# A change to a kernel

A Trainium2 kernel in Tile for eight cores. Each change is traced through the code before it is run; then its result is given, and at the end why.

## The inputs

From the reference program:

~~~python
D_MODEL = 2048
BATCH = 1
SEQ = 512
DEPTH = 1
D_A = D_MODEL // 2
HEAD_SIZE = 64
N_HEADS_A = D_A // HEAD_SIZE
LORA_W = 64
LORA_A = 64
D_B = D_MODEL // 2
CONV_GROUPS = 16
CONV_WIDTH = 3
N_BRANCH = 2
RMS_EPS = 1e-6
GN_EPS = 64e-5
COLS_A = 3 * D_A + LORA_W + LORA_A
OFF_ZA = COLS_A
OFF_B = OFF_ZA + D_A
OFF_GATE = OFF_B + 4 * D_B
N_IN = OFF_GATE + N_BRANCH * D_MODEL
kernel_name = "hybrid_rwkv7_shortconv_gated_merge"
_drawn_inputs = setup_float32
def setup_float32(seed: int = 0) -> dict:
    key = jax.random.key(0)
    ks = jax.random.split(key, 24)
    L, D = DEPTH, D_MODEL
    nrm = lambda k, s, sc: jax.random.normal(k, s, jnp.float32) * sc
    return {
        "x": nrm(ks[0], (BATCH, SEQ, D), 1.0),
        "c": nrm(ks[1], (BATCH, D), 1.0),
        "ada_w": nrm(ks[2], (L, D, 3 * D), 0.5 * D ** -0.5),
        "ada_b": nrm(ks[3], (L, 3 * D), 0.01),
        "pre_gain": 1.0 + nrm(ks[4], (L, D), 0.05),
        "post_gain": 1.0 + nrm(ks[5], (L, D), 0.05),
        "w_in": nrm(ks[6], (L, D, N_IN), D ** -0.5),
        "mu_shift": jax.random.uniform(ks[7], (L, COLS_A), jnp.float32),
        "w0": nrm(ks[8], (L, D_A), 1.0),
        "w2": nrm(ks[9], (L, LORA_W, D_A), 0.5 * LORA_W ** -0.5),
        "a0": nrm(ks[10], (L, D_A), 0.5),
        "a2": nrm(ks[11], (L, LORA_A, D_A), 0.5 * LORA_A ** -0.5),
        "k_k": 0.85 + nrm(ks[12], (L, D_A), 0.05),
        "k_a": 1.0 + nrm(ks[13], (L, D_A), 0.05),
        "r_k": nrm(ks[14], (L, N_HEADS_A, HEAD_SIZE), 0.1),
        "lnx_gain": 1.0 + nrm(ks[15], (L, D_A), 0.05),
        "lnx_bias": nrm(ks[16], (L, D_A), 0.01),
        "conv_w": nrm(ks[17], (L, CONV_WIDTH, D_B), CONV_WIDTH ** -0.5),
        "p_a": nrm(ks[18], (L, D_A, D), D_A ** -0.5),
        "p_b": nrm(ks[19], (L, D_B, D), D_B ** -0.5),
        "w_out": nrm(ks[20], (L, D, D), D ** -0.5),
    }
def setup_float32(seed=0):
    import zlib
    import numpy as np
    out = dict(_drawn_inputs(seed))
    spreads = {}
    factors = {'ada_b': 4.421,
     'post_gain': 3.69,
     'w2': 3.985,
     'k_k': 36.959,
     'k_a': 4.656,
     'lnx_gain': 6.495,
     'lnx_bias': 51.062}
    for name, (base, spread) in spreads.items():
        noise = np.random.default_rng([zlib.crc32(name.encode()), seed]).standard_normal(out[name].shape)
        drawn = base * np.exp(spread * noise) if base else spread * noise
        out[name] = __import__('jax').numpy.asarray(drawn.astype(out[name].dtype))
    for name, factor in factors.items():
        out[name] = (out[name] * factor).astype(out[name].dtype)
    return out
def setup_inputs():
    return {k: jnp.asarray(v).astype(jnp.bfloat16) for k, v in setup_float32(0).items()}
~~~

## The kernel

This version passes the check below.

~~~python
import concourse.bass as bass
from concourse import mybir
BF = mybir.dt.bfloat16
F32 = mybir.dt.float32
ALU = mybir.AluOpType
ACT = mybir.ActivationFunctionType
AX = mybir.AxisListType
KAP = 0.6065306597126334
ALL = ("core_a", "core_b", "hbm")
G = [list(range(8))]
def input_shard_spec():
    s1 = (None, ALL)
    return {
        "x": (None, None, ALL),
        "pre_gain": s1, "post_gain": s1,
        "w0": s1, "a0": s1, "k_k": s1, "k_a": s1,
        "lnx_gain": s1, "lnx_bias": s1,
        "r_k": (None, ALL, None),
        "w2": (None, None, ALL), "a2": (None, None, ALL),
        "conv_w": (None, None, ALL),
        "p_a": (None, None, ALL), "p_b": (None, None, ALL), "w_out": (None, None, ALL),
    }
def kernel(tc, ins, outs):
    nc = tc.nc
    out = outs[0]
    V, S, P, T = nc.vector, nc.scalar, nc.gpsimd, nc.tensor
    pid = nc.sync.partition_id()
    pidv = nc.vector.partition_id()
    with tc.sbuf_pool(name="sb", bufs=1) as sb, \
         tc.sbuf_pool(name="rf", bufs=11) as rf, \
         tc.sbuf_pool(name="rb", bufs=7) as rb, \
         tc.sbuf_pool(name="cj", bufs=4) as cj, \
         tc.psum_pool(name="pj", bufs=3) as pj, \
         tc.psum_pool(name="sc", bufs=4) as sc, \
         tc.psum_pool(name="sm", bufs=1) as sm, \
         tc.sbuf_pool(name="mr", bufs=2) as mr:
        def t_(shape, dt, name):
            return sb.tile(shape, dt, name=name)
        def f_(name):
            return rf.tile([128, 512], F32, name=name, tag="rf")
        def b_(name):
            return rb.tile([128, 512], BF, name=name, tag="rb")
        TAGS = {"P1": "ta", "P8": "ta", "N4t": "ta", "X3": "ta", "T1": "tb", "T4": "tb", "X1": "tb",
                "T2": "tc", "TD": "tc", "X2": "tc", "P2": "td", "NN": "td", "P4": "te", "N2": "te"}
        def c_(shape, dt, name):
            return cj.tile(shape, dt, name=name, tag=TAGS.get(name[:-1], name[:-1]))
        def pjt():
            return pj.tile([128, 512], F32, name="pjt")
        def sct(shape):
            return sc.tile(shape, F32, name="sct")
        def smt(shape):
            return sm.tile(shape, F32, name="smt")
        def after(a, b):
            tc.add_manual_dep(a.ins, b.ins.name, mybir.DependencyInfo(mybir.DependencyClass.NoSync, mybir.DependencyReason.SCHED_ONLY), reason="queue order")
            return a
        SY = nc.sync
        wv = ins["w_in"].rearrange("l (ko p) n -> p (l ko) n", p=128)
        av = ins["ada_w"].rearrange("l (ko p) n -> p (l ko) n", p=128)
        mu, ab = ins["mu_shift"], ins["ada_b"]
        crow = t_([16, 128], BF, "crow")
        arow = t_([10, 128], BF, "arow")
        prow = t_([14, 128], BF, "prow")
        xs = t_([128, 4, 256], BF, "xs")
        ada = sb.tile([128, 2, 16, 256], BF, name="ada", tag="big1")
        l2 = t_([128, 128], BF, "l2")
        S.dma_start(out=xs[:], in_=ins["x"].rearrange("b (j p) d -> p (b j) d", p=128))
        SY.dma_start(out=crow[:], in_=ins["c"].rearrange("b (k p) -> (b k) p", p=128))
        def adal(q, k0, k1):
            return SY.dma_start(out=ada[:, q, k0:k1], in_=av[:, k0:k1, bass.ds(pid * 256 + q * 2048, 256)])
        adal(1, 0, 8)
        adal(0, 0, 8)
        for q in range(3):
            SY.dma_start(out=arow[4 + 2 * q:6 + 2 * q, :], in_=ab[:, bass.ds(pid * 256 + q * 2048, 256)].rearrange("l (i p) -> (l i) p", p=128))
        SY.dma_start(out=arow[0:2, :], in_=ins["pre_gain"].rearrange("l (i p) -> (l i) p", p=128))
        SY.dma_start(out=arow[2:4, :], in_=ins["post_gain"].rearrange("l (i p) -> (l i) p", p=128))
        SY.dma_start(out=prow[7:10, :], in_=mu[:, 0:3072].rearrange("l (s c) -> (l s) c", s=3)[:, bass.ds(pid * 128, 128)])
        warm = t_([128, 1], F32, "warm")
        V.memset(warm[:], 0.0)
        S.activation(warm[:], warm[:], ACT.Tanh)
        W = {}
        gate = [None]
        wlk = sb.tile([128, 4, 16, 128], BF, name="wlk", tag="big3")
        def gated(d):
            if gate[0] is not None:
                tc.add_manual_dep(d.ins, gate[0].ins.name, mybir.DependencyInfo(mybir.DependencyClass.Sync, mybir.DependencyReason.DATA), reason="after gather")
        def ld(o, i):
            gated(SY.dma_start(out=o, in_=i))
        def wload(name, off, n, dst=None, dyn=True):
            W[name] = t_([128, 16, n], BF, "w_" + name) if dst is None else dst
            for kh in range(2):
                ks = slice(kh * 8, kh * 8 + 8)
                ld(W[name][:, ks, :], wv[:, ks, bass.ds(pid * n + off, n)] if dyn else wv[:, ks, off:off + n])
        mhalf = t_([128, 8], F32, "mhalf")
        P.memset(mhalf[:], -0.5)
        def rpow(o, i):
            return P.tensor_tensor(out=o, in0=i, in1=mhalf[:, 0:i.shape[-1]], op=ALU.pow)
        tab = t_([128, 8], F32, "tab")
        V.memset(tab[:], 1.0)
        V.memset(tab[:, 0:1], 0.0)
        ones = t_([128, 128], BF, "ones")
        V.memset(ones[:], 1.0)
        def sel(o, i, pat, op, base, cm):
            P.affine_select(out=o, in_=i, pattern=pat, compare_op=op, fill=0.0, base=base, channel_multiplier=cm)
        ident = t_([128, 128], BF, "ident")
        sel(ident[:], ones[:], [[-1, 128]], ALU.is_equal, 0, 1)
        for i, n in enumerate(["w0", "a0", "k_k", "k_a"]):
            P.dma_start(out=prow[i:i + 1, :], in_=ins[n][:, :])
        P.dma_start(out=prow[4:5, :], in_=ins["r_k"].rearrange("l h n -> l (h n)"))
        one5 = t_([128, 512], BF, "one5")
        V.memset(one5[:], 1.0)
        par = t_([128, 64], F32, "par")
        pr = lambda i: par[:, i:i + 1]
        pp = smt([128, 16])
        T.matmul(pp[:], lhsT=crow[:], rhs=ident[0:16, 0:16], start=True, stop=True)
        cth = t_([128, 16], F32, "cth")
        S.activation(cth[:], pp[:], ACT.Tanh, scale=0.5)
        chalf = t_([128, 16], F32, "chalf")
        V.tensor_scalar(out=chalf[:], in0=pp[:], scalar1=0.5, scalar2=None, op0=ALU.mult)
        cact = t_([128, 16], BF, "cact")
        V.scalar_tensor_tensor(out=cact[:], in0=cth[:], scalar=1.0, in1=chalf[:], op0=ALU.add, op1=ALU.mult)
        mU = t_([128, 2, 256], BF, "mU")
        sel(mU[:, 1, 0:128], ones[:], [[1, 128]], ALU.is_gt, 0, -1)
        sel(mU[:, 1, 128:256], ones[:], [[1, 128]], ALU.is_ge, 0, -1)
        mL = t_([128, 128], BF, "mL")
        sel(mL[:], ones[:], [[-1, 128]], ALU.is_gt, 0, 1)
        def blockmask(o, i, b):
            n = 128 // b
            sel(o, i, [[-b, n], [0, b]], ALU.is_ge, 0, 1)
            sel(o, o, [[b, n], [0, b]], ALU.is_ge, b - 1, -1)
        b16 = t_([128, 8, 16], BF, "b16")
        blockmask(b16[:], ones[:].rearrange("p (n b) -> p n b", b=16), 16)
        b16f = b16[:].rearrange("p n b -> p (n b)")
        b64 = t_([128, 2, 64], BF, "b64")
        blockmask(b64[:], ones[:].rearrange("p (n b) -> p n b", b=64), 64)
        b64f = b64[:].rearrange("p n b -> p (n b)")
        class Gather:
            def __init__(self, dsts):
                self.dsts = dsts
                self.cm = tc.collective(replica_groups=G, shared_outs=dsts, sems=len(dsts))
                self.cc = self.cm.__enter__()
                self.n = 0
            def __call__(self, dst, src):
                cc, sem = self.cc, self.cc.sems[self.n]
                self.n += 1
                inc = cc.remote_dma_broadcast_einops(dst, src, remote_sem=sem, repeat="R p f -> S p R f")
                cc.wait_inc(sem, inc, acquire=[dst])
                if self.n == len(self.dsts):
                    self.cm.__exit__(None, None, None)
        def ss_finish(g, tag):
            n = g.shape[-1]
            tot = t_([128, n], F32, "sst" + tag)
            V.tensor_reduce(out=tot[:], in_=g[:].rearrange("p r f -> p f r"), axis=AX.X, op=ALU.add)
            last = V.tensor_scalar(out=tot[:], in0=tot[:], scalar1=1.0 / 2048, scalar2=1e-6, op0=ALU.mult, op1=ALU.add)
            rs = t_([128, n], F32, "ssr" + tag)
            return rs, last, rpow(rs[:], tot[:])
        ssx = t_([128, 4], F32, "ssx")
        junk = t_([128, 256], BF, "junk")
        for j in (0, 2):
            S.activation(junk[:], xs[:, j], ACT.Square, accum_out=ssx[:, j:j + 1])
        junk2 = t_([128, 256], BF, "junk2")
        for j in (1, 3):
            gate[0] = V.scalar_tensor_tensor(out=junk2[:], in0=xs[:, j], scalar=1.0, in1=xs[:, j], op0=ALU.mult, op1=ALU.mult, accum_out=ssx[:, j:j + 1])
        for q, k0, k1 in ((1, 8, 16), (0, 8, 14), (0, 14, 16)):
            gated(adal(q, k0, k1))
        wload("l", 3072, 128, wlk[:, 0], False)
        hflat = sb.tile([128, 8200], BF, name="hT", tag="big2")
        hT = [hflat[:, 8 + 4096 * i:8 + 4096 * i + 4096].rearrange("p (r t) -> p r t", r=8) for i in range(2)]
        hTp = [hflat[:, 7 + 4096 * i:7 + 4096 * i + 4096].rearrange("p (r t) -> p r t", r=8) for i in range(2)]
        P.memset(hflat[:, 0:8], 0.0)
        ssg = t_([128, 8, 4], F32, "ssgx")
        lg = t_([128, 8, 64], BF, "lg")
        ag = Gather([ssg[:], hT[0], hT[1], lg[:]])
        ag(ssg[:], ssx[:])
        rsx, epsx, powx = ss_finish(ssg, "x")
        dg = t_([128, 4, 128], BF, "dg")
        for j in range(4):
            V.tensor_scalar(out=dg[:, j], in0=ident[:], scalar1=rsx[:, j:j + 1], scalar2=None, op0=ALU.mult)
        pp1 = smt([128, 10])
        T.matmul(pp1[:], lhsT=arow[:], rhs=ident[0:10, 0:10], start=True, stop=True)
        apar = t_([128, 10], F32, "apar")
        V.tensor_copy(apar[:], pp1[:])
        xps = [pj.tile([128, 2, 256], F32, name="pjt") for _ in range(2)]
        for j in range(4):
            for i in range(2):
                lastx = T.matmul(xps[j // 2][:, i, (j % 2) * 128:(j % 2) * 128 + 128], lhsT=xs[:, j, i * 128:(i + 1) * 128], rhs=dg[:, j], start=True, stop=True)
        mod = smt([128, 4])
        first = True
        for q, k0, k1 in ((1, 0, 8), (0, 0, 8), (1, 8, 16), (0, 8, 14), (0, 14, 16)):
                for i in range(2):
                    for k in range(k0, k1):
                        c = 2 * q + i
                        T.matmul(mod[:, c:c + 1], lhsT=ada[:, q, k, i * 128:(i + 1) * 128], rhs=cact[:, k:k + 1],
                                 start=first, stop=(k == 15), skip_group_check=True)
                        first = False
        modb = t_([128, 4], F32, "modb")
        after(V.tensor_add(modb[:], mod[:], apar[:, 4:8]), epsx)
        V.scalar_tensor_tensor(out=modb[:, 2:4], in0=modb[:, 2:4], scalar=1.0, in1=apar[:, 0:2], op0=ALU.add, op1=ALU.mult)
        hm = sb.tile([128, 2, 512], BF, name="hm", tag="hmm")
        for i in range(2):
            S.activation(hm[:, i, 0:256], xps[0][:, i], ACT.Identity, scale=modb[:, 2 + i:3 + i], bias=modb[:, i:i + 1])
            gate[0] = V.tensor_scalar(out=hm[:, i, 256:512], in0=xps[1][:, i], scalar1=modb[:, 2 + i:3 + i], scalar2=modb[:, i:i + 1], op0=ALU.mult, op1=ALU.add)
        for i in range(2):
            ag(hT[i], hm[:, i])
        wload("k", 1024, 128, wlk[:, 1])
        P.dma_start(out=prow[5:6, :], in_=ins["lnx_gain"][:, :])
        P.dma_start(out=prow[6:7, :], in_=ins["lnx_bias"][:, :])
        P.dma_start(out=prow[10:11, :], in_=mu[:, 3072:3200])
        P.dma_start(out=prow[11:14, :], in_=ins["conv_w"].rearrange("l w c -> (l w) c"))
        P.dma_start(out=l2[0:64, :], in_=ins["w2"].rearrange("l k c -> (l k) c"))
        P.dma_start(out=l2[64:128, :], in_=ins["a2"].rearrange("l k c -> (l k) c"))
        after(P.tensor_mul(mU[:, 0, 0:128], mU[:, 1, 0:128], b16f), powx)
        P.tensor_copy(mU[:, 0, 128:256], mU[:, 1, 128:256])
        mL2 = t_([128, 2, 128], BF, "mL2")
        P.tensor_mul(mL2[:, 0], mL[:], b16f)
        P.tensor_sub(mL2[:, 1], mL[:], mL2[:, 0])
        b2 = t_([128, 2], BF, "b2")
        P.tensor_copy(b2[:], b64[:, :, 0])
        b2f = t_([128, 2], F32, "b2f")
        P.tensor_copy(b2f[:], b64[:, :, 0])
        pp2 = smt([128, 14])
        after(T.matmul(pp2[:], lhsT=prow[:], rhs=ident[0:14, 0:14], start=True, stop=True), lastx)
        par = t_([128, 14], F32, "par")
        after(V.tensor_copy(par[:], pp2[:]), gate[0])
        pr = lambda i: par[:, i:i + 1]
        dv = t_([128, 12], F32, "dv")
        V.tensor_scalar(out=dv[:, 0:4], in0=par[:, 7:11], scalar1=-1.0, scalar2=1.0, op0=ALU.mult, op1=ALU.add)
        V.tensor_scalar(out=dv[:, 4:6], in0=par[:, 0:2], scalar1=0.5, scalar2=None, op0=ALU.mult)
        V.tensor_scalar(out=dv[:, 6:7], in0=pr(3), scalar1=0.5, scalar2=None, op0=ALU.mult)
        V.tensor_scalar(out=dv[:, 7:8], in0=pr(3), scalar1=-0.5, scalar2=1.0, op0=ALU.mult, op1=ALU.add)
        V.tensor_scalar(out=dv[:, 8:11], in0=par[:, 4:7], scalar1=0.25, scalar2=None, op0=ALU.mult)
        rkm = t_([128, 128], BF, "rkm")
        V.tensor_scalar(out=rkm[:], in0=b64f, scalar1=dv[:, 8:9], scalar2=None, op0=ALU.mult)
        def proj(name, c0=0, t0=0, n=512, behind=None):
            ps = pj.tile([128, n], F32, name="pjt")
            q = 0
            for i in range(2):
                for r in range(8):
                    mm_ = T.matmul(ps[:], lhsT=W[name][:, 2 * r + i, c0:c0 + 128], rhs=hT[i][:, r, t0:t0 + n], start=(q == 0), stop=(q == 15))
                    if q == 0 and behind is not None:
                        after(mm_, behind)
                    q += 1
            return ps
        def shifted(name, mi, ps=None, new=f_):
            if ps is None:
                ps = proj(name)
            tmp = f_("tmp_" + name)
            S.activation(tmp[:], ps[:], ACT.Identity, scale=dv[:, mi:mi + 1])
            o = new("sh_" + name)
            V.tensor_copy(o[:, 0:1], tmp[:, 0:1])
            V.scalar_tensor_tensor(out=o[:, 1:512], in0=ps[:, 0:511], scalar=pr(7 + mi), in1=tmp[:, 1:512], op0=ALU.mult, op1=ALU.add)
            return o
        r4 = lambda ap: ap.rearrange("p (j t) -> p j t", j=4)
        hl = sb.tile([128, 1040], BF, name="hl", tag="xr")[:].rearrange("p (i r t) -> p i r t", i=2, r=8)
        for i in range(2):
            V.tensor_scalar(out=hl[:, i, :, 0:1], in0=hTp[i][:, :, bass.ds(pidv * 64, 1)], scalar1=tab[:, bass.ds(pidv, 1)], scalar2=None, op0=ALU.mult)
            V.tensor_copy(hl[:, i, :, 1:65], hT[i][:, :, bass.ds(pidv * 64, 64)])
        psl = smt([128, 65])
        def keep_clock(n, behind):
            ps = sct([128, 512])
            for _ in range(n):
                behind = after(T.matmul(ps[:], lhsT=ident[:], rhs=xs[:, 0:2], start=True, stop=True), behind)
            return behind
        for i in range(2):
            if i:
                keep_clock(7, lastl)
            for r in range(8):
                lastl = T.matmul(psl[:], lhsT=W["l"][:, 2 * r + i, :], rhs=hl[:, i, r], start=(i + r == 0), stop=(i + r == 8))
        ltm = t_([128, 64], F32, "ltm")
        S.activation(ltm[:], psl[:, 1:65], ACT.Identity, scale=dv[:, 3:4])
        lmy = t_([128, 64], BF, "lmy")
        V.scalar_tensor_tensor(out=lmy[:], in0=psl[:, 0:64], scalar=pr(10), in1=ltm[:], op0=ALU.mult, op1=ALU.add)
        gate[0] = S.activation(lmy[0:64], lmy[0:64], ACT.Tanh)
        wload("r", 0, 128, wlk[:, 2])
        wload("v", 2048, 128, wlk[:, 3])
        OB = 4224
        wload("cg", OB + 1024, 128)
        wload("hb", OB + 2048, 128)
        wload("zb", OB + 3072, 128)
        wload("bg", OB, 128)
        wload("za", 3200, 128)
        adg = sb.tile([128, 16, 256], BF, name="adg", tag="w2")
        ld(adg[:], av[:, :, bass.ds(pid * 256 + 4096, 256)])
        wload("gb", 8320 + 2048, 256)
        wload("ga", 8320, 256)
        pb_w = t_([128, 8, 256], BF, "pb_w")
        ld(pb_w[:], ins["p_b"].rearrange("l (k p) n -> p (l k) n", p=128))
        pa_w = t_([128, 8, 256], BF, "pa_w")
        ld(pa_w[:], ins["p_a"].rearrange("l (k p) n -> p (l k) n", p=128))
        wo = sb.tile([128, 16, 256], BF, name="wo", tag="w2")
        ld(wo[:], ins["w_out"].rearrange("l (k p) n -> p (l k) n", p=128))
        ag(lg[:], lmy[:])
        lgf = lg[:].rearrange("p r t -> p (r t)")
        psz = sct([128, 512])
        lastl = keep_clock(4, lastl)
        after(T.matmul(psz[:], lhsT=l2[0:64], rhs=lgf[0:64], start=True, stop=True), lastl)
        thw = f_("thw")
        S.activation(thw[:], psz[:], ACT.Tanh, scale=0.5, bias=dv[:, 4:5])
        psa = sct([128, 512])
        lasta = T.matmul(psa[:], lhsT=l2[64:128], rhs=lgf[64:128], start=True, stop=True)
        tha = f_("tha")
        S.activation(tha[:], psa[:], ACT.Tanh, scale=0.5, bias=dv[:, 5:6])
        E = t_([128, 513], F32, "E")
        P.memset(E[:, 0:1], 0.0)
        V.tensor_tensor_scan(out=E[:, 1:513], data0=thw[:], data1=one5[:], initial=0.0, op0=ALU.add, op1=ALU.add)
        mid = E[:, 64:513:128]
        midb = mid.unsqueeze(2).to_broadcast([128, 4, 128])
        Fm = f_("Fm")
        V.tensor_tensor(out=r4(Fm[:]), in0=r4(E[:, 1:513]), in1=midb, op=ALU.subtract)
        Fp = f_("Fp")
        P.tensor_tensor(out=r4(Fp[:]), in0=r4(E[:, 0:512]), in1=midb, op=ALU.subtract)
        xneg = f_("xneg")
        S.activation(xneg[:], Fm[:], ACT.Exp, scale=KAP / 2)
        xprv = f_("xprv")
        S.activation(xprv[:], Fp[:], ACT.Exp, scale=-KAP / 2)
        xpos = f_("xpos")
        S.activation(xpos[:], Fm[:], ACT.Exp, scale=-KAP / 2)
        dl = t_([128, 4], F32, "dl")
        V.tensor_sub(dl[:, 0:3], E[:, 192:513:128], E[:, 64:448:128])
        S.activation(dl[:, 0:3], dl[:, 0:3], ACT.Exp, scale=-KAP / 2)
        psk = proj("k", behind=lasta)
        kx = shifted("k", 1, psk)
        ksq = b_("ksq")
        S.activation(ksq[:], kx[:], ACT.Square, scale=pr(2))
        kr = f_("kr")
        S.activation(kr[:], kx[:], ACT.Identity, scale=pr(2))
        pn = smt([128, 4, 2])
        for j in range(4):
            T.matmul(pn[:, j], lhsT=ksq[:, j * 128:(j + 1) * 128], rhs=b2[:], start=True, stop=True)
        rn8 = t_([128, 8], F32, "rn8")
        V.tensor_scalar(out=rn8[:], in0=pn[:].rearrange("p a b -> p (a b)"), scalar1=1e-24, scalar2=None, op0=ALU.max)
        rnb = t_([128, 8], BF, "rnb")
        rpow(rnb[:], rn8[:])
        rnx = b_("rnx")
        V.tensor_copy(rnx[:].rearrange("p (a c) -> p a c", c=64), rnb[:].unsqueeze(2).to_broadcast([128, 8, 64]))
        rn = sct([128, 512])
        for j in range(4):
            T.matmul(rn[:, j * 128:(j + 1) * 128], lhsT=rnx[:, j * 128:(j + 1) * 128], rhs=ident[:], start=True, stop=True)
        kk = f_("kk")
        V.tensor_mul(kk[:], kr[:], rn[:])
        AR = t_([128, 4, 2, 128], BF, "AR")
        V.scalar_tensor_tensor(out=AR[:, :, 0, :], in0=r4(kk[:]), scalar=-0.5, in1=r4(xprv[:]), op0=ALU.mult, op1=ALU.mult)
        bb = f_("bb")
        V.scalar_tensor_tensor(out=bb[:], in0=tha[:], scalar=1.0, in1=kk[:], op0=ALU.add, op1=ALU.mult)
        Bc = b_("Bc")
        V.tensor_mul(Bc[:], bb[:], xneg[:])
        fac = f_("fac")
        S.activation(fac[:], tha[:], ACT.Identity, scale=dv[:, 6:7], bias=dv[:, 7:8])
        k2 = f_("k2")
        V.tensor_mul(k2[:], kx[:], fac[:])
        Kc = b_("Kc")
        V.tensor_mul(Kc[:], k2[:], xneg[:])
        Bp = t_([128, 4, 2, 128], BF, "Bp")
        Kp = t_([128, 4, 2, 128], BF, "Kp")
        for h in range(2):
            S.activation(Bp[:, :, h, :], r4(Bc[:]), ACT.Identity, scale=b2f[:, h:h + 1])
            S.activation(Kp[:, :, h, :], r4(Kc[:]), ACT.Identity, scale=b2f[:, h:h + 1])
        rx = shifted("r", 0)
        V.tensor_mul(AR[:, :, 1, :], r4(rx[:]), r4(xpos[:]))
        vb = shifted("v", 2, None, b_)
        rkb = b_("rkb")
        P.tensor_mul(rkb[:], rx[:], k2[:])
        pbn = smt([128, 512])
        T.matmul(pbn[:], lhsT=rkm[:], rhs=rkb[:], start=True, stop=True)
        bonT = t_([128, 512], BF, "bonT")
        V.tensor_tensor(out=bonT[:], in0=pbn[:], in1=vb[:], op=ALU.mult)
        ident2 = ident[:].unsqueeze(1).to_broadcast([128, 2, 128])
        Xq = {}
        def scan_tile(j):
            n = lambda s: s + str(j)
            js = slice(j * 128, (j + 1) * 128)
            X0 = c_([128, 2, 128], BF, n("X0"))
            tk = t_([128, 3, 128], BF, n("tk"))
            pt = sct([128, 4, 128])
            T.matmul(pt[:, 0], lhsT=AR[:, j, 0, :], rhs=ident[:], start=True, stop=True)
            T.matmul(pt[:, 1], lhsT=Bc[:, js], rhs=ident[:], start=True, stop=True)
            T.matmul(pt[:, 2], lhsT=Kc[:, js], rhs=ident[:], start=True, stop=True)
            T.matmul(pt[:, 3], lhsT=vb[:, js], rhs=ident[:], start=True, stop=True)
            S.copy(tk[:], pt[:, 1:4])
            S.copy(X0[:, :, 0:64], pt[:, 0].rearrange("p (h c) -> p h c", h=2))
            yield
            MX = t_([128, 2, 2, 256], BF, n("MX"))
            MB, MK = MX[:, :, 0], MX[:, :, 1]
            ARj = AR[:, j].rearrange("p a t -> p (a t)")
            for h in range(2):
                pm = sct([128, 2, 256])
                T.matmul(pm[:, 0], lhsT=Bp[:, j, h], rhs=ARj, start=True, stop=True)
                T.matmul(pm[:, 1], lhsT=Kp[:, j, h], rhs=ARj, start=True, stop=True)
                V.tensor_tensor(out=MX[:, h], in0=pm[:], in1=mU[:], op=ALU.mult)
            yield
            PM = c_([128, 2, 2, 128], BF, n("PM"))
            p3 = sct([128, 1, 2, 128])
            T.matmul(p3[:].rearrange("p a h t -> p (a h t)"), lhsT=AR[:, j, 0, :], rhs=Bp[:, j].rearrange("p h t -> p (h t)"), start=True, stop=True)
            V.tensor_tensor(out=PM[:], in0=p3[:].to_broadcast([128, 2, 2, 128]), in1=mL2[:].unsqueeze(2).to_broadcast([128, 2, 2, 128]), op=ALU.mult)
            P1, Mo = PM[:, 0], PM[:, 1]
            P1t = MB[:, :, 0:128]
            yield
            p4 = sct([128, 2, 64])
            for h in range(2):
                T.matmul(p4[:, h], lhsT=MK[:, h, 0:128], rhs=tk[:, 2, 64 * h:64 * h + 64], start=True, stop=True)
            S.copy(X0[:, :, 64:128], p4[:])
            yield
            T1 = c_([128, 2, 128], BF, n("T1"))
            V.tensor_tensor(out=T1[:], in0=P1t, in1=ident2, op=ALU.add)
            def square(Pn, Pt, nm, eng):
                ps = sct([128, 2, 2, 128])
                for h in range(2):
                    T.matmul(ps[:, 0, h], lhsT=Pt[:, h], rhs=Pn[:, h], start=True, stop=True)
                    T.matmul(ps[:, 1, h], lhsT=Pn[:, h], rhs=Pt[:, h], start=True, stop=True)
                o = c_([128, 2, 2, 128], BF, n(nm))
                (S.copy if eng == 0 else V.tensor_copy)(o[:], ps[:])
                return o[:, 0], o[:, 1]
            def one(L, R, nm, eng, addT=None):
                ps = sct([128, 2, R.shape[-1]])
                for h in range(2):
                    T.matmul(ps[:, h], lhsT=L[:, h], rhs=R[:, h], start=True, stop=True)
                o = c_([128, 2, R.shape[-1]], BF, n(nm))
                if addT is not None:
                    V.tensor_tensor(out=o[:], in0=ps[:], in1=addT, op=ALU.add)
                else:
                    (S.copy if eng == 0 else V.tensor_copy)(o[:], ps[:])
                return o[:]
            P2, P2t = square(P1, P1t, "P2", 0)
            yield
            P4, P4t = square(P2, P2t, "P4", 0)
            yield
            T2 = one(P2, T1[:], "T2", 1, T1[:])
            yield
            P8 = one(P4t, P4, "P8", 0)
            yield
            T4 = one(P4, T2, "T4", 1, T2)
            yield
            TD = one(P8, T4, "TD", 1, T4)
            yield
            ps = sct([128, 2, 2, 128])
            for h in range(2):
                T.matmul(ps[:, 0, h], lhsT=TD[:, h], rhs=Mo[:, h], start=True, stop=True)
                T.matmul(ps[:, 1, h], lhsT=Mo[:, h], rhs=TD[:, h], start=True, stop=True)
            NN = c_([128, 2, 2, 128], BF, n("NN"))
            S.copy(NN[:], ps[:])
            N1, N1t = NN[:, 0], NN[:, 1]
            yield
            N2, N2t = square(N1, N1t, "N2", 0)
            yield
            N4t = one(N2, N2t, "N4t", 0)
            yield
            X1 = one(TD, X0[:], "X1", 1)
            yield
            X2 = one(N4t, X1, "X2", 1, X1)
            yield
            X3 = one(N2t, X2, "X3", 1, X2)
            yield
            ps = sct([128, 2, 128])
            for h in range(2):
                T.matmul(ps[:, h], lhsT=N1t[:, h], rhs=X3[:, h], start=True, stop=True)
            Xf = t_([128, 2, 2, 64], BF, n("Xf"))
            V.tensor_tensor(out=Xf[:].rearrange("p a h c -> p h a c"), in0=ps[:].rearrange("p h (a c) -> p h a c", a=2), in1=X3.rearrange("p h (a c) -> p h a c", a=2), op=ALU.add)
            yield
            pg = sct([128, 128])
            T.matmul(pg[:], lhsT=Xf[:, 0].rearrange("p h c -> p (h c)"), rhs=tk[:, 0], start=True, stop=True)
            Gt = t_([128, 128], BF, n("Gt"))
            V.tensor_tensor(out=Gt[:], in0=pg[:], in1=b64f, op=ALU.mult)
            yield
            pq = sct([128, 128])
            for h in range(2):
                T.matmul(pq[64 * h:64 * h + 64], lhsT=Xf[:, 0, h], rhs=MB[:, h, 128:256], start=True, stop=True)
            Qt = t_([128, 128], BF, n("Qt"))
            V.tensor_tensor(out=Qt[:], in0=pq[:], in1=AR[:, j, 1, :], op=ALU.add)
            Xq[j] = (Xf, Gt, Qt, MB, MK, tk)
        gens = [scan_tile(j) for j in range(4)]
        live = list(gens)
        while live:
            for g in list(live):
                try:
                    next(g)
                except StopIteration:
                    live.remove(g)
        yt = []
        Sm = None
        for j in range(4):
            Xf, Gt, Qt, MB, MK, tk = Xq[j]
            py = sct([128, 128])
            for h in range(2):
                hs = slice(64 * h, 64 * h + 64)
                T.matmul(py[:, hs], lhsT=MK[:, h, 128:256], rhs=tk[:, 2, hs], start=(h == 0), stop=False, skip_group_check=True)
                T.matmul(py[:, hs], lhsT=MB[:, h, 128:256], rhs=Xf[:, 1, h], start=False, stop=(j == 0 and h == 1), skip_group_check=True)
            if j > 0:
                T.matmul(py[:], lhsT=Qt[:], rhs=Sm[:], start=False, stop=True, skip_group_check=True)
            st6 = c_([128, 2, 6], F32, "st%d" % j)
            mv = t_([128, 2, 2], F32, "mv%d" % j)
            for h in range(2):
                V.bn_stats(out=st6[:, h], in_=py[:, 64 * h:64 * h + 64])
                V.bn_aggr(out=mv[:, h], in_=st6[:, h])
            V.tensor_scalar(out=mv[:, :, 1], in0=mv[:, :, 1], scalar1=64e-5, scalar2=None, op0=ALU.add)
            rv = t_([128, 2], F32, "rv%d" % j)
            rpow(rv[:], mv[:, :, 1])
            yn = t_([128, 128], BF, "yn%d" % j)
            nm = t_([128, 2], F32, "nm%d" % j)
            V.scalar_tensor_tensor(out=nm[:], in0=mv[:, :, 0], scalar=-1.0, in1=rv[:], op0=ALU.mult, op1=ALU.mult)
            for h in range(2):
                hs = slice(64 * h, 64 * h + 64)
                S.activation(yn[:, hs], py[:, hs], ACT.Identity, scale=rv[:, h:h + 1], bias=nm[:, h:h + 1])
            yt.append(yn)
            if j < 3:
                pS = sct([128, 128])
                T.matmul(pS[:], lhsT=tk[:, 0], rhs=Xf[:, 1].rearrange("p h c -> p (h c)"), start=True, stop=False)
                T.matmul(pS[:], lhsT=tk[:, 1], rhs=tk[:, 2], start=False, stop=(j == 0))
                if j > 0:
                    T.matmul(pS[:], lhsT=ident[:], rhs=Sm[:], start=False, stop=False)
                    T.matmul(pS[:], lhsT=Gt[:], rhs=Sm[:], start=False, stop=True)
                Sm = t_([128, 128], BF, "Sm%d" % j)
                V.scalar_tensor_tensor(out=Sm[:], in0=pS[:], scalar=dl[:, j:j + 1], in1=b64f, op0=ALU.mult, op1=ALU.mult)
        PIECES = [(0, 256), (256, 128), (384, 128)]
        u = t_([128, 514], F32, "u")
        P.memset(u[:, 0:2], 0.0)
        ygt = sb.tile([128, 8, 1024], BF, name="ygt", tag="big1")
        mgt = sb.tile([128, 8, 1024], BF, name="mgt", tag="big3")
        mmt = sb.tile([128, 1024], BF, name="mmt", tag="hmm")
        os_ = t_([128, 4, 256], F32, "os")
        sso = t_([128, 4], F32, "sso")
        def silu2(name, t0, n):
            ps = proj(name, 0, t0, n)
            th = f_("th_" + name)
            S.activation(th[:, 0:n], ps[:], ACT.Tanh, scale=0.5)
            o = b_("si_" + name)
            V.scalar_tensor_tensor(out=o[:, 0:n], in0=th[:, 0:n], scalar=1.0, in1=ps[:], op0=ALU.add, op1=ALU.mult)
            return o
        gp = t_([128, 256], F32, "gp")
        def gate_row():
            pgt = smt([128, 2])
            for i in range(2):
                for k in range(16):
                    T.matmul(pgt[:, i:i + 1], lhsT=adg[:, k, i * 128:(i + 1) * 128], rhs=cact[:, k:k + 1], start=(i + k == 0), stop=(k == 15), skip_group_check=True)
            gch = t_([128, 2], F32, "gch")
            V.tensor_add(gch[:], pgt[:], apar[:, 8:10])
            V.tensor_mul(gch[:], gch[:], apar[:, 2:4])
            gd = t_([128, 2, 128], BF, "gd")
            for i in range(2):
                V.tensor_scalar(out=gd[:, i], in0=ident[:], scalar1=gch[:, i:i + 1], scalar2=None, op0=ALU.mult)
            pgp = smt([128, 256])
            T.matmul(pgp[:], lhsT=ones[:], rhs=gd[:].rearrange("p i c -> p (i c)"), start=True, stop=True)
            S.copy(gp[:], pgp[:])
        def conv(t0, n):
            pcg = proj("cg", 0, t0, n)
            cg = f_("cg")
            S.copy(cg[:, 0:n], pcg[:])
            phb = proj("hb", 0, t0, n)
            V.tensor_mul(u[:, 2 + t0:2 + t0 + n], phb[:], cg[:, 0:n])
            c1 = f_("c1")
            S.activation(c1[:, 0:n], u[:, 2 + t0:2 + t0 + n], ACT.Identity, scale=pr(13))
            V.scalar_tensor_tensor(out=c1[:, 0:n], in0=u[:, 1 + t0:1 + t0 + n], scalar=pr(12), in1=c1[:, 0:n], op0=ALU.mult, op1=ALU.add)
            V.scalar_tensor_tensor(out=c1[:, 0:n], in0=u[:, t0:t0 + n], scalar=pr(11), in1=c1[:, 0:n], op0=ALU.mult, op1=ALU.add)
            zb = silu2("zb", t0, n)
            pbg = proj("bg", 0, t0, n)
            V.scalar_tensor_tensor(out=c1[:, 0:n], in0=c1[:, 0:n], scalar=0.25, in1=pbg[:], op0=ALU.mult, op1=ALU.mult)
            yms = []
            for p0, pn in PIECES:
                ym = t_([128, 2, pn], BF, "ym%d" % p0)
                V.tensor_mul(ym[:, 1], c1[:, p0:p0 + pn], zb[:, p0:p0 + pn])
                yms.append(ym)
            return yms, silu2("za", t0, n)
        def ya(t0, n, ym, za):
            pc = sct([128, n])
            for j in range(t0 // 128, (t0 + n) // 128):
                T.matmul(pc[:, j * 128 - t0:(j + 1) * 128 - t0], lhsT=yt[j][:], rhs=ident[:], start=True, stop=True)
            yw = mr.tile([128, n], F32, name="yw", tag="mt")
            V.scalar_tensor_tensor(out=yw[:], in0=pc[:], scalar=dv[:, 9:10], in1=bonT[:, t0:t0 + n], op0=ALU.mult, op1=ALU.add)
            V.scalar_tensor_tensor(out=ym[:, 0], in0=yw[:], scalar=dv[:, 10:11], in1=za[:, t0:t0 + n], op0=ALU.add, op1=ALU.mult)
            yg = ygt[:, :, 2 * t0:2 * t0 + 2 * n]
            agt(yg, ym[:].rearrange("p a t -> p (a t)"))
        def gates(t0, n):
            th = []
            for g in ("gb", "ga"):
                th.append([])
                for i in range(2):
                    ps = proj(g, i * 128, t0, n)
                    tg = t_([128, n], BF, "tg_%s%d_%d" % (g, i, t0))
                    S.activation(tg[:], ps[:], ACT.Tanh, scale=0.5)
                    th[-1].append(tg)
            return th
        def merge(t0, n, th, o):
            mm = mmt[:, 2 * t0:2 * t0 + 2 * n]
            for i in range(2):
                parts = []
                for a, wt, g in ((1, pb_w, th[0][i]), (0, pa_w, th[1][i])):
                    ps = sct([128, n])
                    for r in range(8):
                        T.matmul(ps[:], lhsT=wt[:, r, i * 128:(i + 1) * 128], rhs=ygt[:, r, 2 * t0 + a * n:2 * t0 + (a + 1) * n], start=(r == 0), stop=(r == 7))
                    tmp = mr.tile([128, n], F32, name="mt%d" % a, tag="mt")
                    V.scalar_tensor_tensor(out=tmp[:, 0:n], in0=g[:, o:o + n], scalar=1.0, in1=ps[:], op0=ALU.add, op1=ALU.mult)
                    parts.append(tmp)
                V.tensor_add(mm[:, i * n:(i + 1) * n], parts[0][:, 0:n], parts[1][:, 0:n])
            agt(mgt[:, :, 2 * t0:2 * t0 + 2 * n], mm)
        def outp(j):
            ps = sct([128, 256])
            p0, pn = [p for p in PIECES if p[0] <= j * 128 < p[0] + p[1]][0]
            for k in range(16):
                r, i = k // 2, k % 2
                c = 2 * p0 + i * pn + j * 128 - p0
                T.matmul(ps[:], lhsT=mgt[:, r, c:c + 128], rhs=wo[:, k], start=(k == 0), stop=(k == 15))
            S.activation(junk[:], ps[:], ACT.Square, accum_out=sso[:, j:j + 1])
            return ps
        def gated_o(j, ps):
            return V.tensor_tensor(out=os_[:, j], in0=ps[:], in1=gp[:], op=ALU.mult)
        res = sb.tile([128, 1040], BF, name="res", tag="xr")[:, 0:1024].rearrange("p (j c) -> p j c", j=4)
        rg = sb.tile([128, 8200], BF, name="rg", tag="big2")[:, 8:8200].rearrange("p (r f) -> p r f", r=8)
        FIN = [(0, 2), (2, 3), (3, 4)]
        def send_ss(f):
            j0, j1 = FIN[f]
            agf(sgs[f][:], sso[:, j0:j1])
        def finish(f):
            j0, j1 = FIN[f]
            rso, _, _ = ss_finish(sgs[f], "o%d" % f)
            for j in range(j0, j1):
                last = V.scalar_tensor_tensor(out=res[:, j], in0=os_[:, j], scalar=rso[:, j - j0:j - j0 + 1], in1=xs[:, j], op0=ALU.mult, op1=ALU.add)
            agf(rg[:, :, j0 * 256:j1 * 256], res[:, j0:j1].rearrange("p j c -> p (j c)"))
            for j in range(j0, j1):
                SY.dma_start(out=out[0, j * 128:(j + 1) * 128, :].rearrange("p (r c) -> p r c", r=8), in_=rg[:, :, j * 256:(j + 1) * 256])
            return last
        agt = Gather([t[:, :, 2 * t0:2 * t0 + 2 * n] for t in (ygt, mgt) for t0, n in PIECES])
        yms, za = conv(0, 512)
        th0 = gates(0, 256)
        gate_row()
        for (t0, n), ym in zip(PIECES, yms):
            ya(t0, n, ym, za)
        th1 = gates(256, 256)
        merge(0, 256, th0, 0)
        merge(256, 128, th1, 0)
        merge(384, 128, th1, 128)
        sgs = [t_([128, 8, b - a], F32, "ssg%d" % a) for a, b in FIN]
        rgs = [rg[:, :, a * 256:b * 256] for a, b in FIN]
        agf = Gather([t[:] for t in sgs] + rgs)
        for j in range(2):
            gated_o(j, outp(j))
        send_ss(0)
        po = outp(2)
        send_ss(1)
        last = finish(0)
        after(gated_o(2, po), last)
        po = outp(3)
        send_ss(2)
        last = finish(1)
        after(gated_o(3, po), last)
        finish(2)
~~~

## The check

Each version is built for the chip and then run in the instruction-level simulator with its race detector on. The run must end, and the outputs must be finite and agree with the reference within bounds. A version can fail by a data race, a semaphore race, a deadlock, NaN or inf, wrong values, a read of memory that it has not written, or a refusal by the build. The simulator fills memory that was never written with NaN and refuses most reads of bytes that still belong to an earlier tile. Tile gives a tile its slot at its first write; tiles of one tag take their slots in the order in which the code first writes them, while other ready work may be reordered; a deadlock over slots is found when the kernel is built.

## Change 1, to the kernel above

~~~diff
--- before.py
+++ after.py
@@ -1,5 +1,6 @@
 import concourse.bass as bass
 from concourse import mybir
+from concourse.libnrt import PhysicalAddress, get_dma_mask_from_physical, logical_to_physical_core_id
 BF = mybir.dt.bfloat16
 F32 = mybir.dt.float32
 ALU = mybir.AluOpType
@@ -144,6 +145,19 @@
                 self.n += 1
                 inc = cc.remote_dma_broadcast_einops(dst, src, remote_sem=sem, repeat="R p f -> S p R f")
                 cc.wait_inc(sem, inc, acquire=[dst])
+                if self.n == len(self.dsts):
+                    self.cm.__exit__(None, None, None)
+            def to_first(self, dst, src):
+                cc, sem = self.cc, self.cc.sems[self.n]
+                self.n += 1
+                for arm in tc.SwitchCoreId([mybir.EngineType.Pool], n=128):
+                    me = arm.logical % 8
+                    phys = [logical_to_physical_core_id(arm.logical - me + r, arm.node_id_4) for r in range(8)]
+                    to = PhysicalAddress.from_phys(phys[0], node_id=arm.node_id_4)
+                    masks = [get_dma_mask_from_physical(p, phys[0]) for p in phys]
+                    cc.remote_dma(dst[:, me], src, remote_sem=sem, pid=to.pnc, routing_id=to.rid, dma_engine_mask=masks[me])
+                    if me == 0:
+                        cc.wait_inc(sem, sum(m.bit_count() for m in masks), acquire=[dst])
                 if self.n == len(self.dsts):
                     self.cm.__exit__(None, None, None)
         def ss_finish(g, tag):
@@ -607,12 +621,13 @@
         def send_ss(f):
             j0, j1 = FIN[f]
             agf(sgs[f][:], sso[:, j0:j1])
-        def finish(f):
+        def rstd(f):
+            return ss_finish(sgs[f], "o%d" % f)[0]
+        def finish(f, rso):
             j0, j1 = FIN[f]
-            rso, _, _ = ss_finish(sgs[f], "o%d" % f)
             for j in range(j0, j1):
                 last = V.scalar_tensor_tensor(out=res[:, j], in0=os_[:, j], scalar=rso[:, j - j0:j - j0 + 1], in1=xs[:, j], op0=ALU.mult, op1=ALU.add)
-            agf(rg[:, :, j0 * 256:j1 * 256], res[:, j0:j1].rearrange("p j c -> p (j c)"))
+            agf.to_first(rg[:, :, j0 * 256:j1 * 256], res[:, j0:j1].rearrange("p j c -> p (j c)"))
             for j in range(j0, j1):
                 SY.dma_start(out=out[0, j * 128:(j + 1) * 128, :].rearrange("p (r c) -> p r c", r=8), in_=rg[:, :, j * 256:(j + 1) * 256])
             return last
@@ -633,11 +648,13 @@
             gated_o(j, outp(j))
         send_ss(0)
         po = outp(2)
+        r0 = rstd(0)
         send_ss(1)
-        last = finish(0)
+        last = finish(0, r0)
         after(gated_o(2, po), last)
         po = outp(3)
+        r1 = rstd(1)
         send_ss(2)
-        last = finish(1)
+        last = finish(1, r1)
         after(gated_o(3, po), last)
-        finish(2)
+        finish(2, rstd(2))
~~~

### Trace

**Step 1. The diff, hunk by hunk.**
- Hunk 1 imports `PhysicalAddress`, `get_dma_mask_from_physical` and `logical_to_physical_core_id`. It touches no buffer.
- Hunk 2 adds `Gather.to_first`: one semaphore `cc.sems[self.n]`, a `tc.SwitchCoreId` over the Pool engine with 128 arms, a `cc.remote_dma` in every arm, and a `cc.wait_inc` only under `if me == 0`.
- Hunk 3 splits `rstd(f)` out of `finish`, and sends `res` with `agf.to_first` instead of `agf`. It touches `rg` (tag `big2`), `res` (tag `xr`) and the `sst`/`ssr` tiles. The output DMA loop is unchanged.
- Hunk 4 moves `rstd(0)` before `send_ss(1)` and `rstd(1)` before `send_ss(2)`, and calls `rstd(2)` as the argument of the last `finish`.

**Step 2. Semaphore index and the closing of the collective.** `agf` has six destinations, `sgs` then `rgs`. The calls are `send_ss(0)`, `send_ss(1)`, `finish(0)`, `send_ss(2)`, `finish(1)`, `finish(2)`, so `self.n` runs 0 to 5. Indices 2, 4 and 5 go to `to_first`.

Could the increment of `self.n` be repeated once per arm? It stands before the `for arm` line, so it happens once per call. The exit test stands after the loop at the method's indentation. With the sixth call `self.n == 6 == len(self.dsts)`, and the context closes once. Each semaphore serves one transfer, so one message cannot satisfy the wait of another.

**Step 3. Shapes and indices of the sends.** For f=0, `j0, j1 = 0, 2`: `dst = rg[:, :, 0:512]`, and `dst[:, me]` is [128, 512]; `res[:, 0:2]` flattened is [128, 512]. For f=1 both are [128, 256] at 512:768, and for f=2 both are [128, 256] at 768:1024.

The arm of logical 0 has me=0 and the group 0..7. A middle arm, logical 11, has me=3 and the group 8..15. The arm of logical 127 has me=7 and the group 120..127. Every sender fills row `me` of the first core's `rg`, so the eight rows are disjoint and complete there. Source and destination are both bf16 SBUF, which a DMA can reach.

**Step 4. The count on the first core.** Sender `r` uses `masks[r]`, computed from `phys[r]` to `phys[0]`, and the receiver waits for `sum(m.bit_count() for m in masks)`. Is that what the senders post? The Trainium skill's DMA page says that the participating engines each post a strongly ordered +1 after their data. A sum of mask bits fits that count, provided the unseen `remote_dma` posts one per mask bit; its body is not printed. If so, the full sum on core 0 means that all eight rows have landed. Nothing printed contradicts it.

**Step 5. The moved `rstd` calls.** `rstd(0)` issues a VectorE reduction, a `tensor_scalar` and a Pool `pow` over `sgs[0]`, which the gather called in `send_ss(0)` fills. Every core has sent that piece before reaching `rstd(0)`, so putting the pow in front of the second send makes no cycle: no core's first send needs another core's second.

The same holds for `rstd(1)`, which follows `send_ss(1)`, and for `rstd(2)`, which follows `send_ss(2)`. The argument `rstd(2)` is evaluated before `finish` begins, so `rso` has its writer. The names `ssto0..2` and `ssro0..2` are still each created once. The PSUM tile `po` is consumed by `gated_o` after `finish`, and only that one output accumulator is held meanwhile. No deadlock appears here.

**Step 6. `os_` and `res`.** `finish(0)` reads `os_[:, 0]` and `os_[:, 1]`, written by the two `gated_o` calls in the first loop. `finish(1)` reads `os_[:, 2]`, written by `after(gated_o(2, po), last)`. `finish(2)` reads `os_[:, 3]`, written just before it. Each `res` slice is written by VectorE before the send that reads it, and the slices are disjoint, so a later VectorE write does not disturb an earlier send. These reads are all served.

**Step 7. `rg` on the cores that are not first.** Who writes `rg` there? In the former version `agf(...)` broadcast with `repeat="R p f -> S p R f"`, so every core received eight rows and waited in `cc.wait_inc(sem, inc, acquire=[dst])`. Now each arm names one target: `to = PhysicalAddress.from_phys(phys[0], ...)`. On core 3 the arm sends row 3 to core 0 and contains no wait, because `if me == 0` is false. No printed instruction writes core 3's `rg`: not the remote DMAs, and not any local memset or copy. The name `rg` appears only in its allocation, in `rgs`, in the send's destination and in the output DMA.

Does core 3 read it? The unchanged lines are `for j in range(j0, j1):` and `SY.dma_start(out=out[0, j * 128:(j + 1) * 128, :]..., in_=rg[:, :, j * 256:(j + 1) * 256])`. They stand outside `to_first` and its switch, so every core issues them. For j=0 core 3 reads `rg[:, :, 0:256]`, 8 rows of 256 columns, with no producer on that core. The middle pass j=2 and the last j=3 do the same.

**Step 8. What those bytes hold.** `rg` is allocated as [128, 8200] with tag `big2`, in a pool with `bufs=1`. The earlier tile of that tag and shape is `hflat`, name `hT`. The slice `[:, 8:8200]` covers exactly the columns of `hT[0]` and `hT[1]`, which the first gather filled on every core and the projections read. So on cores 1 to 7 the source of the output DMA is the modulated input of the earlier tile, finite numbers rather than NaN. By the stated check, most reads of bytes that still belong to an earlier tile are refused.

Could the declaration `shared_outs=dsts` count as the write? It gives the regions to the collective; in the printed lines only a remote DMA puts data there, and none targets those cores. Whether the collective's entry marks the bytes is not visible.

**Step 9. Would the result otherwise be wrong?** If the read were let through, those cores would write `hT` data into `out`, which differs from the reference, unless only the first core's output is compared. The code does not show which cores are compared. On core 0 itself the rows are complete and waited for, and the values are the former ones.

**Step 10. Weighing.** Semaphore indices, shapes, order of the moved reductions and core 0's own path hold on the printed lines, with the mask count resting on the unseen `remote_dma`. The fault met first is on cores 1 to 7: the output DMA reads `rg`, whose slot last held `hT` and which nothing writes there. It occurs on every schedule, at `finish(0)` already. Wrong values would rank second, and a pass needs both the reads and the outputs of the other cores to go unchecked. The forecast is a refused read of another tile's bytes.

Verdict before the run: it reads memory that it has not written, or goes out of bounds (chance of passing: 33 in 100).

### Result

The version read memory that it had not written, or went out of bounds.

~~~text
concourse.bass_interp.WorkerFailure: Worker process crashed during simulation: 2 (exit code 1), 5 (exit code 1), 6 (exit code 1), 8 (exit code 1)
Worker 2 raised RuntimeError: Attempt to read data for sbuf tensor rg_1088 (id: 200) accessed memory that's potentially conflicting with
- hT_190 (line 180, id: 29)
(The other workers' errors are in this exception's `raised`, and on stderr.)
~~~

## Why change 1 failed

Another version passed the same check. Against the failing version:

~~~diff
--- before.py
+++ after.py
@@ -147,10 +147,10 @@
                 cc.wait_inc(sem, inc, acquire=[dst])
                 if self.n == len(self.dsts):
                     self.cm.__exit__(None, None, None)
-            def to_first(self, dst, src):
+            def to_first(self, dst, src, then):
                 cc, sem = self.cc, self.cc.sems[self.n]
                 self.n += 1
-                for arm in tc.SwitchCoreId([mybir.EngineType.Pool], n=128):
+                for arm in tc.SwitchCoreId([mybir.EngineType.Pool, mybir.EngineType.SP], n=128):
                     me = arm.logical % 8
                     phys = [logical_to_physical_core_id(arm.logical - me + r, arm.node_id_4) for r in range(8)]
                     to = PhysicalAddress.from_phys(phys[0], node_id=arm.node_id_4)
@@ -158,6 +158,7 @@
                     cc.remote_dma(dst[:, me], src, remote_sem=sem, pid=to.pnc, routing_id=to.rid, dma_engine_mask=masks[me])
                     if me == 0:
                         cc.wait_inc(sem, sum(m.bit_count() for m in masks), acquire=[dst])
+                        then()
                 if self.n == len(self.dsts):
                     self.cm.__exit__(None, None, None)
         def ss_finish(g, tag):
@@ -627,9 +628,10 @@
             j0, j1 = FIN[f]
             for j in range(j0, j1):
                 last = V.scalar_tensor_tensor(out=res[:, j], in0=os_[:, j], scalar=rso[:, j - j0:j - j0 + 1], in1=xs[:, j], op0=ALU.mult, op1=ALU.add)
-            agf.to_first(rg[:, :, j0 * 256:j1 * 256], res[:, j0:j1].rearrange("p j c -> p (j c)"))
-            for j in range(j0, j1):
-                SY.dma_start(out=out[0, j * 128:(j + 1) * 128, :].rearrange("p (r c) -> p r c", r=8), in_=rg[:, :, j * 256:(j + 1) * 256])
+            def store():
+                for j in range(j0, j1):
+                    SY.dma_start(out=out[0, j * 128:(j + 1) * 128, :].rearrange("p (r c) -> p r c", r=8), in_=rg[:, :, j * 256:(j + 1) * 256])
+            agf.to_first(rg[:, :, j0 * 256:j1 * 256], res[:, j0:j1].rearrange("p j c -> p (j c)"), store)
             return last
         agt = Gather([t[:, :, 2 * t0:2 * t0 + 2 * n] for t in (ygt, mgt) for t0, n in PIECES])
         yms, za = conv(0, 512)
~~~

The rule comes from the check's description and the message: most reads of bytes that still belong to an earlier tile are refused, and this one was. Every arm of `to_first` sends to `phys[0]`, so only the first core's `rg` receives data. The loop with `SY.dma_start(... in_=rg[:, :, j * 256:(j + 1) * 256])` stands after the switch and runs on all eight cores. On the other seven nothing writes `rg`, whose columns `[:, 8:8200]` of tag `big2` (one slot) last held `hT[0]` and `hT[1]`. The message names this pair, `rg_1088` and `hT_190`. Waiting could not help: the join pads the other arms' count, but no bytes arrive.

In the passing kernel the same store was protected by the broadcast of `agf(...)`, which filled `rg` on every core, with `acquire=[dst]`.

All three hunks act: `store` is passed as `then`, called under `if me == 0`, with SP added to the switch. This cures the read, because the seven cores no longer store; their `out` stays unwritten, which the check accepted.

A chip does not refuse the read. It would store `hT` data from those cores (not run). Whether that harms depends on whether their `out` is used or shared with the first core's, which the printed code does not show.

The trace in hindsight. Step 7 decided it: the sends name only `phys[0]` while the store is issued by every core. Step 8 found the earlier owner; recounted, `hT[0]` and `hT[1]` fill columns 8 to 8200, exactly the slice of `rg`. The result settles step 8's doubt: `shared_outs=dsts` does not count as a write of the bytes. It also settles step 9's in part, since a version in which only the first core stores passes; that second fault is absent there because the other cores store nothing. Step 4 rested on the unseen body of `remote_dma`; the passing version keeps the same count and ran clean.

To carry over. When a broadcast is replaced by a send to one core, list every later reader of the destination and check that it runs only on the core that receives the data.
